# A change to a kernel

A Trainium2 kernel in Tile. Each change is traced through the code before it is run; then its result is given, and at the end why.

## The inputs

From the reference program:

~~~python
D_MODEL = 1024
BATCH = 1
SEQ = 512
DEPTH = 2
DA_HEADS = 4
DA_QK_DIM = 64
DA_V_DIM = 2 * DA_QK_DIM
DA_ROT_DIM = DA_QK_DIM // 4
ROPE_THETA = 500000.0
Q_BLOCK = 128
RET_HEADS = 4
RET_QK_DIM = 32
RET_V_DIM = 2 * RET_QK_DIM
RET_THETA = 10000.0
RET_CHUNK = 128
POOL_GROUPS = 4
POOL_DIM = 64
POOL_WINDOWS = (2, 4, 8, 16)
DA_WIDTH = DA_HEADS * DA_V_DIM
RET_WIDTH = RET_HEADS * RET_V_DIM
POOL_WIDTH = POOL_GROUPS * POOL_DIM
MIX_WIDTH = DA_WIDTH + RET_WIDTH + POOL_WIDTH
SPLIT_SIZES = (DA_HEADS * 2 * DA_QK_DIM, DA_HEADS * 2 * DA_QK_DIM, DA_WIDTH,
               RET_HEADS * RET_QK_DIM, RET_HEADS * RET_QK_DIM, RET_WIDTH, RET_WIDTH,
               POOL_WIDTH)
IN_WIDTH = 2560
D_FF = 2816
CONV_WIDTH = 3
EPS = 1e-6
N_META = 16
GRID_W = 64
GLA_HEADS = 4
GLA_DK = 64
GLA_DV = 128
GLA_KEY = GLA_HEADS * GLA_DK
GLA_VAL = GLA_HEADS * GLA_DV
GLA_RANK = 16
GLA_TAU = 16.0
CHUNK = 64
ATT_HEADS = 8
ATT_KV_HEADS = 2
HEAD_DIM = 64
ATT_Q = ATT_HEADS * HEAD_DIM
def setup_inputs(seed=0):
    out = dict(first_inputs(seed))
    for name, value in second_inputs(seed + 1).items():
        if name != "x":
            out[name + "_2"] = value
    return out
def setup_inputs(seed=0):
    import zlib
    import numpy as np
    out = dict(_drawn_inputs(seed))
    spreads = {}
    factors = {'meta_tokens_2': 3.312,
     'norm_gains_2': 4.562,
     'gla_b2_2': 5.688,
     'gla_gn_2': 8.0,
     'q_norm_2': 8.0,
     'k_norm_2': 8.0,
     'b_merge_2': 8.0,
     'final_norm_2': 2.731}
    for name, (base, spread) in spreads.items():
        noise = np.random.default_rng([zlib.crc32(name.encode()), seed]).standard_normal(out[name].shape)
        drawn = base * np.exp(spread * noise) if base else spread * noise
        out[name] = __import__('jax').numpy.asarray(drawn.astype(out[name].dtype))
    for name, factor in factors.items():
        out[name] = (out[name] * factor).astype(out[name].dtype)
    return out
~~~

## The kernel

This version passes the check below. Parts that the changes do not touch are left out, as marked.

~~~python
import math
from contextlib import ExitStack
import numpy as np
import concourse.bacc as bacc
import concourse.bass as bass
import concourse.tile as tile
from concourse import mybir
from concourse._compat import with_exitstack
from concourse.bass_utils import run_bass_kernel_spmd
F32 = mybir.dt.float32
F32R = mybir.dt.float32r
BF16 = mybir.dt.bfloat16
I32 = mybir.dt.int32
AF = mybir.ActivationFunctionType
ALU = mybir.AluOpType
AX = mybir.AxisListType
PSUM = bass.MemoryType.PSUM
D = 1024
NX = 512
NMETA = 16
T2 = NX + NMETA
NK = 8
DFF = 2816
NF = DFF // 128
L = 2
EPS = 1e-6
LAM_INIT = [0.8 - 0.6 * math.exp(-0.3 * l) for l in range(L)]
V1 = 213
V2 = 48
SW8 = [i + 8 if i < 8 else (i - 8 if i < 16 else i) for i in range(32)]
SW16 = [(i + 16) % 32 for i in range(32)]
NSLOT = 63
FA = (1.5, 0.8)
FQ = 4.0
LAG = 2
PO = ()
PR = 0
NR = 5
FRL = 1.5
FRN = 2.0
VG = 3
RG = 10
FG = (2.5, 1.0)
FR = 0.0
WB = {"raw": 3, "whi": 5, "wlo": 5}
ORD = "f A0 B0 C1 D1 f E2 F2 G3"
VQ = 1
UO = ((0, 1, 2, 3),) * 3 + ((3, 2, 1, 0),)
FD = (1.3, 1.3, 1.3, 1.3, 1.3, 1.3)
MID = 4
class Net:
    def __init__(self, ctx, tc, d):
        nc = self.nc = tc.nc
        self.tc = tc
        self.d = d
        self.n = 0
        self.xp = ctx.enter_context(tc.tile_pool(name="xp", bufs=1))
        self.cp = ctx.enter_context(tc.tile_pool(name="cp", bufs=1))
        self.sp = ctx.enter_context(tc.tile_pool(name="sp", bufs=NSLOT))
        self.mp = ctx.enter_context(tc.tile_pool(name="mp", bufs=24))
        self.qp = ctx.enter_context(tc.tile_pool(name="qp", bufs=8))
        self.wp = ctx.enter_context(tc.tile_pool(name="wp", bufs=4))
        self.pstack = ctx.enter_context(ExitStack())
        self.block = 0
        self.filler = iter(())
        self.got = {}
        self.cst = self.cp.tile([128, 144], F32, name="cst")
        self.v2 = self.cp.tile([128, 2 * V2 + 8], F32, name="v2")
        self.v1 = self.slot("v1")
        self.xt = [self.xp.tile([128, T2], F32, name=f"xt{k}") for k in range(NK)]
        nc.scalar.dma_start(self.v1[:, : 2 * V1], d["vec1"])
        nc.gpsimd.dma_start(self.cst, d["cst"])
        nc.scalar.dma_start(self.v2, d["vec2"])
        self.pre = []
        self.ident = self.cst[:, 0:128]
        self.c1024 = self.cst[:, 128:129]
        self.c128 = self.cst[:, 129:130]
        self.hm64 = self.cst[:, 130:132]
    def begin(self, srcs, T, g):
        nc = self.nc
        self.pre = [self.wload(s) for s in srcs]
        for k in range(NK):
            nc.sync.dma_start(self.xt[k][:, :NX], self.d["x"][k])
        for k in range(NK):
            nc.gpsimd.dma_start(self.xt[k][:, NX:T2], self.d["meta"][k])
        c = slice(0, T)
        xs = [self.xsplit(k, g(k), c) for k in range(NK)]
        for k in range(NK):
            self.sumsq(k, self.xt[k][:, c], c)
        return xs
    def nm(self, s):
        self.n += 1
        return f"{s}_{self.n}"
    def slot(self, name, dt=F32):
        return self.sp.tile([128, T2], dt, tag="s", name=self.nm(name))
    def small(self, name, dt=F32):
        return self.mp.tile([128, 32], dt, tag="m", name=self.nm(name))
    def sq128(self, name):
        return self.qp.tile([128, 128], F32, tag="q", name=self.nm(name))
    def psum(self, block):
        if block == self.block:
            return
        self.pstack.close()
        self.block = block
        mk = lambda n, b: self.pstack.enter_context(self.tc.tile_pool(name=n, bufs=b, space=PSUM))
        if block == 1:
            self.psF, self.psA = mk("psF", 2), mk("psA", 4)
        else:
            self.psP = mk("psP", 3)
        self.psS = mk(f"psS{block}", 2)
    def P(self, name):
        return self.psP.tile([128, 2, 512], F32, tag="P", name=self.nm(name))
    def S(self, name):
        return self.psS.tile([128, 512], F32, tag="S", name=self.nm(name))
    def F(self, name):
        return self.psF.tile([128, 512], F32, tag="F", name=self.nm(name))
    def A(self, name):
        return self.psA.tile([128, 512], F32, tag="A", name=self.nm(name))
    @staticmethod
    def flat(p):
        return p.rearrange("p a b -> p (a b)")[:, 256 : 256 + T2]
    def fill(self, us):
        while us > 0:
            c = next(self.filler, None)
            if c is None:
                return
            us -= c
    def need(self, *keys):
        for k in keys:
            while k not in self.got:
                if next(self.filler, None) is None and k not in self.got:
                    raise KeyError(k)
        r = [self.got.pop(k) for k in keys]
        return r if len(r) > 1 else r[0]
    def drain(self):
        for _ in self.filler:
            pass
    def wload(self, src):
        if self.pre:
            return self.pre.pop(0)
        nc = self.nc
        n = src.shape[-1]
        tile_ = lambda name, dt: self.wp.tile([128, 1024], dt, tag=name, name=self.nm(name), bufs=WB[name])
        raw = tile_("raw", F32)
        nc.sync.dma_start(raw[:, :n], src)
        hi, lo = tile_("whi", F32R), tile_("wlo", F32R)
        nc.scalar.activation(hi[:, :n], raw[:, :n], AF.Copy)
        nc.vector.tensor_tensor(out=lo[:, :n], in0=raw[:, :n], in1=hi[:, :n], op=ALU.subtract)
        return hi, lo
    def split(self, a, name):
        nc = self.nc
        T = a.shape[-1]
        h = self.slot(name + "h", F32R)
        l = self.slot(name + "l", F32R)
        nc.scalar.activation(h[:, :T], a, AF.Copy)
        nc.vector.tensor_tensor(out=l[:, :T], in0=a, in1=h[:, :T], op=ALU.subtract)
        return h, l
    def mm3(self, ps, w, wc, xs, T, first, last, M=128, halves=(0, 1)):
        nc = self.nc
        wh, wl = w
        xh, xl = xs
        whole = T == NX and len(halves) == 2
        for i, (a, b) in enumerate(((wh, xh), (wh, xl), (wl, xh))):
            st, sp = first and i == 0, last and i == 2
            lh = a[:, wc : wc + M]
            if whole:
                nc.tensor.matmul(ps[:M, :], lhsT=lh, rhs=b[:, :NX], start=st, stop=sp)
                continue
            for h in halves:
                c = slice(0, 256) if h == 0 else slice(256, T)
                if T == NX:
                    o = ps[:M, c]
                else:
                    o = ps[:M, 0, 256:512] if h == 0 else ps[:M, 1, 0 : T - 256]
                nc.tensor.matmul(o, lhsT=lh, rhs=b[:, c], start=st, stop=sp)
    def outs(self, n, T, name="g", tag=None):
        if self.block == 1:
            ps = [(tag or self.A)(name) for _ in range(n)]
            return [(p, p) for p in ps]
        ps = [self.P(name) for _ in range(n)]
        return [(p[:, 0, :], p[:, 0, :]) if T == NX else (p, self.flat(p)) for p in ps]
    def group(self, srcs, xs, T, ps, halves=((0, 1),), r=None):
        ws = [self.wload(c) for c in srcs]
        rb = None
        for hv in halves:
            for k in range(NK):
                for w, o in zip(ws, ps):
                    self.mm3(o[0], w, k * 128, xs[k], T, k == 0, k == NK - 1, halves=hv)
                if r is not None and hv is halves[-1] and k == MID:
                    rb = self.stats2(r, T)
        return rb
    def job(self, key, srcs, xs, T, evac, M=128):
        us = (6 * 0.113 if T == T2 else 3 * 0.216)
        res = []
        for i, src in enumerate(srcs):
            w = self.wload(src)
            p = self.outs(1, T, tag=self.block == 1 and self.F)[0]
            for k in range(NK):
                self.mm3(p[0], w, k * M, xs[k], T, k == 0, k == NK - 1, M)
                yield us
            res.append(evac(i, p[1]))
        self.got[key] = res[0] if len(res) == 1 else res
    def xsplit(self, k, g, c=slice(0, NX), dst=None):
        if g is None:
            return None
        nc = self.nc
        x = self.xt[k][:, c]
        h, l = dst or (self.slot("xh", F32R), self.slot("xl", F32R))
        nc.scalar.activation(h[:, c], x, AF.Copy, scale=g)
        nc.vector.scalar_tensor_tensor(out=l[:, c], in0=x, scalar=g, in1=h[:, c], op0=ALU.mult, op1=ALU.subtract)
        return h, l
    def sumsq(self, k, src, c):
        nc = self.nc
        if k == 0:
            if c.start == 0:
                self.acc = self.slot("acc")
            nc.scalar.activation(self.acc[:, c], src, AF.Square)
        else:
            sq = self.slot("sq")
            nc.scalar.activation(sq[:, c], src, AF.Square)
            nc.vector.tensor_tensor(out=self.acc[:, c], in0=self.acc[:, c], in1=sq[:, c], op=ALU.add)
    def finish(self, k, T, g):
        c = slice(0, T)
        r = self.xsplit(k, g, c)
        self.sumsq(k, self.xt[k][:, c], c)
        return r
    def compact(self, sq, blocks, col, ps, off=0, stride=1):
        nc = self.nc
        w = col.shape[-1]
        for b in blocks:
            n = 128 if b < 4 else NMETA
            c = off + b * stride
            nc.tensor.matmul(ps[:n, c : c + w], lhsT=sq[:, b * 128 : b * 128 + n], rhs=col, start=True, stop=True)
    def rsqrt(self, ps, blocks, w, f=None, scale=None):
        nc = self.nc
        meta = 4 in blocks
        a0, n = w * blocks[0], w * (blocks[-1] + 1)
        m0 = 4 * w
        t = self.small("rs_t")
        if meta:
            nc.gpsimd.memset(t[:, m0:n], 1.0)
        parts = [(128, blocks[0], min(blocks[-1] + 1, 4))] + ([(NMETA, 4, 5)] if meta else [])
        for p, b0, b1 in parts:
            o, i = t[:p, w * b0 : w * b1], ps[:p, w * b0 : w * b1]
            if f is not None:
                ft = f[:p, b0:b1].unsqueeze(2).to_broadcast([p, b1 - b0, w])
                o3, i3 = (v.rearrange("p (b w) -> p b w", w=w) for v in (o, i))
                nc.vector.tensor_tensor(out=o3, in0=i3, in1=ft, op=ALU.mult)
                i = o
            if scale is None:
                nc.vector.tensor_scalar(out=o, in0=i, scalar1=EPS, scalar2=None, op0=ALU.add)
            else:
                nc.vector.tensor_scalar(out=o, in0=i, scalar1=scale, scalar2=EPS, op0=ALU.mult, op1=ALU.add)
        ty = self.small("rs_y")
        t, y, a, b = t[:, a0:n], ty[:, a0:n], self.small("rs_a")[:, a0:n], self.small("rs_b")[:, a0:n]
        nc.vector.tensor_scalar(
            out=a.bitcast(I32), in0=t.bitcast(I32), scalar1=1, scalar2=None, op0=ALU.logical_shift_right
        )
# ... lines 259 to 269 left out
    def bcast(self, r, blocks, o, heads=1, stride=None, off=0, base=0):
        nc = self.nc
        stride = stride or heads
        m = 128 // heads
        for b in blocks:
            n = 128 if b < 4 else NMETA
            c = off + b * stride
            t0 = 128 * b - base
            for h in range(heads):
                nc.tensor.matmul(
                    o[m * h : m * h + m, t0 : t0 + n], lhsT=r[:n, c + h : c + h + 1].to_broadcast([n, m]),
                    rhs=self.ident[:n, :n], start=True, stop=True,
                )
    def bc_ps(self, T):
        return self.S("bc") if T == NX else self.flat(self.P("bc"))
    def stats(self, T):
        ps = self.S("ssq")
        bl = range(4 if T == NX else 5)
        self.compact(self.acc, bl, self.c1024, ps)
        return self.rsqrt(ps, bl, 1)
    def stats2(self, r, T):
        rb = self.slot("rbc")
        for bl in (range(4),) if T == NX else (range(4), (4,)):
            bc = self.S("bc")
            t0 = 128 * bl[0]
            n = min(T - t0, NX)
            self.bcast(r, bl, bc, base=t0)
            self.nc.scalar.copy(rb[:, t0 : t0 + n], bc[:, :n])
        return rb
    def mul_r(self, ps, rb, name):
        T = ps.shape[-1]
        t = self.slot(name)
        self.nc.vector.tensor_tensor(out=t[:, :T], in0=ps, in1=rb[:, :T], op=ALU.mult)
        return t
    def rope(self, t, C, Sn, mask, T, name, pool=None):
        nc = self.nc
        s = self.slot(name + "s")
        nc.vector.stream_shuffle(out=s[:, :T], in_=t[:, :T], mask=mask)
        o = self.slot(name)
        (pool or nc.vector).tensor_tensor(out=o[:, :T], in0=t[:, :T], in1=C[:, :T], op=ALU.mult)
        nc.vector.tensor_tensor(out=s[:, :T], in0=s[:, :T], in1=Sn[:, :T], op=ALU.mult)
        nc.vector.tensor_tensor(out=o[:, :T], in0=o[:, :T], in1=s[:, :T], op=ALU.add)
        return o
    def load(self, name, src, n):
        t = self.slot(name)
        self.nc.gpsimd.dma_start(t[: src.shape[0], :n], src)
        return t
    def c1(self, l, off):
        return lambda k: self.v1[:, l * V1 + off + k : l * V1 + off + k + 1]
    def evac_y(self, m, ps, c, gcol, y=None):
        nc = self.nc
        y = y or self.slot("y")
        self.sumsq(m, ps, c)
        nc.scalar.activation(y[:, c], ps, AF.Copy, scale=gcol(m))
        return y
    def out1(self, srcs, ks, ins, ys, gcol, next_g, tn):
# ... lines 326 to 329 left out
        H = (slice(0, 256), slice(256, NX))
# ... lines 331 to 362 left out
    def mixer1(self, l, xs):
        nc, d = self.nc, self.d
        wi = d["w_in"]
        T = NX
        B4 = range(4)
        V = slice(0, NX)
# ... lines 369 to 384 left out
        else:
            rb = self.group([wi[l, 0], wi[l, 1], wi[l, 4]], xs, T, ps[:3], halves=((0,), (1,)), r=r)
        r8 = self.small("r8")
        nc.vector.tensor_scalar(out=r8[:, 0:4], in0=r[:, 0:4], scalar1=0.125, scalar2=None, op0=ALU.mult)
        nc.vector.tensor_scalar(out=r8[:, 4:8], in0=r[:, 0:4], scalar1=-0.125, scalar2=None, op0=ALU.mult)
# ... lines 390 to 392 left out
        def job_vr():
            wv = [self.wload(d["w_vr"][l, c]) for c in range(2)]
            vr = [self.slot("vr") for _ in range(2)]
            for b in B4:
# ... lines 397 to 409 left out
                for j in range(2 * (b % 2)):
                    c = slice(256 * j, 256 * j + 256)
                    nc.scalar.activation(vr[b // 2][:, c], pv[:, c], AF.Copy, scale=r[:, b - 1 + j : b + j])
            self.got["vr"] = vr
        def job_u1():
            w = self.wload(wi[l, 5])
            p = self.A("u1")
            for k in range(NK):
                self.mm3(p, w, k * 128, xs[k], T, k == 0, k == NK - 1)
                yield 0.65
            self.got["u1"] = p
        def evac_g(i, p):
            g = self.mul_r(p, rb, "gr")
            nc.scalar.activation(g[:, V], g[:, V], AF.Silu)
            return g
        def job_vda():
# ... lines 426 to 439 left out
            for b in B4:
                nc.scalar.activation(vda[b][:, V], pv[b], AF.Copy, scale=r[:, b : b + 1])
            self.got["vda"] = vda
        PE_ = lambda m: nc.gpsimd if m in PO else nc.vector
# ... lines 444 to 464 left out
        def jobs():
            yield from job_u1()
            yield from job_vr()
            for h in range(5):
                if h == VG:
                    yield from self.job("g", [wi[l, 2], wi[l, 3]], xs, T, evac_g)
                if h == VQ:
                    yield from job_vda()
                if h == 4:
                    break
                yield from self.job(("qk", h), [wi[l, 6 + 2 * h], wi[l, 7 + 2 * h]], xs, T, evac_qk)
        self.filler = jobs()
        def pool_half(i, p):
# ... lines 478 to 492 left out
            for hf in range(2):
# ... lines 494 to 498 left out
                )
                tmp = self.small("pt")
                nc.vector.tensor_tensor(out=tmp[a, :16], in0=s[a, 16:32], in1=rec[a, c0 : c0 + 16], op=ALU.mult)
                nc.vector.tensor_tensor(out=pl[a, :16], in0=tmp[a, :16], in1=u[a, 16:32], op=ALU.subtract)
            return pl
        def pool_out(i, pl):
            py = self.S("py")
            nc.tensor.matmul(py, lhsT=pw[:, 128 * i : 128 * i + 128], rhs=pl[:, V], start=True, stop=True)
            yp = self.slot("yp")
            nc.scalar.activation(yp[:, V], py, AF.Copy, scale=self.c1(l, 35)(i))
            return self.split(yp[:, V], "op")
        qr = self.rope(self.mul_r(ps[0][1], rb, "qr"), crt, srt, SW16, T, "qrr")
# ... lines 511 to 513 left out
        vr = self.need("vr")
        self.fill(FR)
        po = [self.A("or") for _ in range(2)]
        osl = []
# ... lines 518 to 532 left out
        for i in range(2):
            for j in range(4):
                n = NX - 128 * j
                ph = []
                for hh in range(2):
# ... lines 538 to 545 left out
                    ph.append(p)
                self.fill(FRL)
                if pend:
                    ret_pv(*pend.pop())
                pend.append((i, j, ph))
            if i == 0:
                o_pool.append(pool_out(0, pl0))
                pl1 = pool_half(1, u1)
        self.fill(FRL)
        ret_pv(*pend.pop())
        o_pool.append(pool_out(1, pl1))
        def ret_norm(i):
# ... lines 558 to 562 left out
            nc.scalar.activation(sq[:, V], os[:, V], AF.Square)
            self.fill(FRN)
            va = self.S("va")
            self.compact(sq, B4, self.hm64, va, 0, 2)
            rv = self.rsqrt(va, B4, 2)
            self.fill(FRN)
            bc = self.S("bcr")
            self.bcast(rv, B4, bc, heads=2)
# ... lines 571 to 575 left out
        def ret_gate():
            gs = self.need("g")
            for i, os in enumerate(o_ret):
                nc.vector.tensor_tensor(out=os[:, V], in0=os[:, V], in1=gs[i][:, V], op=ALU.mult)
                o_ret[i] = mixl[4 + i] = self.split(os[:, V], "ore")
        mbf = self.cp.tile([128, 128], BF16, name=self.nm("mbf"), tag="mbf")
        ibf = self.cp.tile([128, 128], BF16, name=self.nm("ibf"), tag="ibf")
        nc.vector.tensor_copy(mbf, msk[:, :128])
        nc.vector.tensor_copy(ibf, self.ident)
        ls = self.small("ls")
        for i in range(2):
            pr = self.slot("lp")
# ... lines 588 to 590 left out
            nc.vector.reduce_sum(out=ls[:, i : i + 1], in_=pr[:, :64], axis=AX.X)
        nc.scalar.activation(ls[:, :2], ls[:, :2], AF.Exp)
        nlam = self.small("nlam")
        nc.vector.tensor_tensor(out=nlam[:, :1], in0=ls[:, 1:2], in1=ls[:, 0:1], op=ALU.subtract)
        nc.vector.tensor_scalar(
# ... lines 596 to 606 left out
        def s1(h, i):
            if i == UO[h][0]:
                qk[h] = self.need(("qk", h))
                dr[h] = self.small("dr")
            qh, kh = qk[h]
            n = 128 * (i + 1)
            qb = slice(n - 128, n)
            st = self.small("dst")
            scs = []
            for m in range(2):
# ... lines 617 to 624 left out
        def sB(h, i, st, scs):
# ... lines 626 to 630 left out
            for m in range(2):
                nc.scalar.activation(
                    p[m][:, :n], scs[m][:, :n], AF.Exp, scale=r8[:, i : i + 1], bias=st[:, 2 + m : 3 + m],
                    accum_out=st[:, 4 + m : 5 + m],
                )
# ... lines 636 to 644 left out
        def s2(h, i, p):
            n = 128 * (i + 1)
            tr = self.S("dtr")
            for j in range(i + 1):
                nc.tensor.transpose(tr[:, 128 * j : 128 * j + 128], p[:, 128 * j : 128 * j + 128], self.ident)
            return tr
        def sD(h, i, tr):
            n = 128 * (i + 1)
            at = self.slot("dat")
            nc.scalar.copy(at[:, :n], tr[:, :n])
            return at
        od = {}
        def s3(h, i, at):
            if i == UO[h][0]:
                od[h] = self.S("od"), self.small("dss")
            o, ss = od[h]
            c = slice(128 * i, 128 * i + 128)
            for j in range(i + 1):
                nc.tensor.matmul(
                    o[:, c], lhsT=at[:, 128 * j : 128 * j + 128], rhs=vda[j][:, 128 * h : 128 * h + 128],
                    start=j == 0, stop=j == i,
                )
        def s4(h, i):
# ... lines 668 to 673 left out
            for _ in range(2):
                nc.vector.tensor_tensor(out=ss[:, 0:4], in0=ss[:, 0:4], in1=r1, op=ALU.mult)
            rv = self.rsqrt(ss, B4, 1, scale=1.0 / 128)
            nc.vector.tensor_tensor(out=rv[:, 0:4], in0=rv[:, 0:4], in1=r1, op=ALU.mult)
            os = self.slot("dos")
# ... lines 679 to 683 left out
        def fin2(os):
            tr = self.S("dto")
            for b in B4:
                c = slice(128 * b, 128 * b + 128)
                nc.tensor.transpose(tr[:, c], os[:, c], self.ident)
            h, l = self.slot("odh", F32R), self.slot("odl", F32R)
            g = nlam[:, 1:2]
            nc.scalar.activation(h[:, V], tr, AF.Copy, scale=g)
            nc.vector.scalar_tensor_tensor(
                out=l[:, V], in0=tr, scalar=g, in1=h[:, V], op0=ALU.mult, op1=ALU.subtract
            )
            o_da.append((h, l))
        mixl = {6: o_pool[0], 7: o_pool[1]}
        wouts = {}
        def wo_group(ms, tag):
            p = self.outs(len(ms), T, "wo", tag)
            w = [self.wload(d["w_out"][l, m]) for m in ms]
            wouts[ms] = (p, w)
            for n, k in enumerate(worder[:7]):
                while len(o_da) <= k if k < 4 else k not in mixl:
                    yield 1e9
                src = o_da[k] if k < 4 else mixl[k]
                for j in range(len(ms)):
                    self.mm3(p[j][0], w[j], 128 * k, src, T, n == 0, False)
                    yield 0.65
        def tail_jobs(t):
            yield from t
            yield from wo_group((0, 1), self.F)
        self.filler = tail_jobs(self.filler)
        q4 = []
        N = 16
# ... lines 715 to 736 left out
        for n in range(N + 5):
            if n == RG:
                ret_gate()
            for o in ORD.split():
                if o == "f":
                    self.fill(FD[n // 4])
                else:
                    step(o[0], n - int(o[1]))
        while q4:
            fin2(q4.pop(0)[1])
        self.fill(1e8)
        for _ in wo_group((2, 3), self.A):
            pass
# ... lines 750 to 766 left out
    def mlp1(self, l, xs, next_g, tn):
        nc, d = self.nc, self.d
        V = slice(0, NX)
# ... lines 770 to 773 left out
        def conv(m):
            cs = []
            for c, u in zip((m, m + NF), pend[m]):
                o = self.slot("cc")
                nc.scalar.activation(o[:, V], u[:, 16:T2], AF.Identity, scale=w2(c), bias=cb(c))
                for s, w in ((15, w1), (14, w0)):
                    nc.vector.scalar_tensor_tensor(
# ... lines 781 to 825 left out
    def down(self, srcs, acts, T, p):
        for c in range(3):
            w = self.wload(srcs[c])
            for k in range(8 * c, min(8 * c + 8, NF)):
                self.mm3(p[0], w, 128 * (k % 8), acts[k], T, k == 0, k == NF - 1)
    def c2(self, l, off):
        return lambda k: self.v2[:, l * V2 + off + k : l * V2 + off + k + 1]
    def ffn2(self, l, f, xs, next_g, out=None):
        nc, d = self.nc, self.d
        T = NX if (l, f) == (L - 1, 1) else T2
# ... lines 836 to 902 left out
    def finals(self, out, rb, c):
        nc = self.nc
        for k in range(NK):
            y = self.slot("fy")
            nc.vector.scalar_tensor_tensor(
                out=y[:, c], in0=self.xt[k][:, c], scalar=self.v2[:, 2 * V2 + k : 2 * V2 + k + 1],
                in1=rb[:, c], op0=ALU.mult, op1=ALU.mult,
            )
            (nc.sync if k % 2 else nc.scalar).dma_start(out[k][:, c], y[:, c])
    def mixer2(self, l, xs, next_g):
        nc, d = self.nc, self.d
        last = l == L - 1
        T = T2
        TO = NX if last else T2
        B5 = range(5)
        BO = range(4 if last else 5)
        self.psum(2)
        w2 = d["w_in2"]
        PERM = lambda b: (128, b * 128) if b < 4 else (NMETA, NX)
        ropc = self.load("ropc", d["rope_ax"][0], T)
        rops = self.load("rops", d["rope_ax"][1], T)
        ps = self.outs(2, T)
        r = self.stats(T)
        rb = self.group([w2[l, 0], w2[l, 1]], xs, T, ps, r=r)
        r2 = self.small("r2")
        nc.gpsimd.memset(r2[:, 4:5], 1.0)
        nc.vector.tensor_tensor(out=r2[:, 0:4], in0=r[:, 0:4], in1=r[:, 0:4], op=ALU.mult)
        nc.vector.tensor_tensor(out=r2[:NMETA, 4:5], in0=r[:NMETA, 4:5], in1=r[:NMETA, 4:5], op=ALU.mult)
        qc, qs = self.slot("qc"), self.slot("qs")
        vc = self.c2(l, 28)
        nc.vector.tensor_scalar_mul(qc, ropc, vc(0))
        nc.vector.tensor_scalar_mul(qs, rops, vc(1))
        nc.vector.tensor_scalar_mul(ropc, ropc, vc(2))
        nc.vector.tensor_scalar_mul(rops, rops, vc(3))
        def to_tok(t, blocks):
            p = self.P("tt")
            for b in blocks:
                n, t0 = PERM(b)
                o = p[:, 0, t0 : t0 + 128] if b < 4 else p[:n, 1, :128]
                nc.tensor.transpose(o, t[:, t0 : t0 + n], self.ident)
            return p
        va = [self.slot("va") for _ in range(4)]
        vam = self.slot("vam")
        def evac_t(name):
            return lambda i, p: self.mul_r(p, rb, name)
        def evac_raw(i, p):
            t = self.slot("qx")
            nc.scalar.copy(t, p)
            return t
        def evac_lr(i, p):
            lr = self.slot("lr")
            nc.vector.tensor_tensor(out=lr[:32], in0=p[:32], in1=rb[:32], op=ALU.mult)
            nc.gpsimd.memset(lr[32:33, :], 1.0)
            return lr
        def put_v(h, t):
            p = to_tok(t, B5)
            for b in range(4):
                nc.scalar.copy(va[b][:, 128 * h : 128 * h + 128], p[:, 0, 128 * b : 128 * b + 128])
            nc.scalar.copy(vam[:NMETA, 128 * h : 128 * h + 128], p[:NMETA, 1, :128])
        def gate(i, m):
            g = self.need(("g", i, m))
            nc.scalar.activation(g[:, :TO], g[:, :TO], AF.Sigmoid, bias=self.c2(l, 32 + 8 * i)(m))
            return g
        def jobs():
            for j in range(1, 4):
                yield from self.job(("q", j), [w2[l, 2 + j]], xs, T, evac_raw)
            yield from self.job("lr", [d["w_lr"][l]], xs, T, evac_lr, M=32)
            for i in range(2):
                yield from self.job(("qa", i), [w2[l, 6 + i]], xs, T, evac_t("qa"))
                yield from self.job(("ka", i), [w2[l, 8 + i]], xs, T, evac_t("ka"))
            pend = None
            for h in range(4):
                yield from self.job("tva", [w2[l, 10 + h]], xs, T, evac_t("tva"))
                if pend:
                    put_v(*pend)
                    yield 0.6
                pend = (h, self.got.pop("tva"))
            yield from self.job(("r", 0), [w2[l, 14]], xs, TO, evac_t("ra"))
            put_v(*pend)
            self.got["v"] = True
            for h in range(1, 4):
                yield from self.job(("r", h), [w2[l, 14 + h]], xs, TO, evac_t("ra"))
            for i in (1, 0):
                for m in range(NK):
                    yield from self.job(("g", i, m), [w2[l, 18 + 8 * i + m]], xs, TO, evac_t("gg"))
            for m in range(NK):
                p = self.outs(1, TO, "pb")[0]
                w = self.wload(d["w_pab"][l, m][:, 512:])
                for k in range(4):
                    self.mm3(p[0], w, 128 * k, o_b[k], TO, k == 0, k == 3)
                    yield 0.68
                g = gate(1, m)
                nc.vector.tensor_tensor(out=g[:, :TO], in0=p[1], in1=g[:, :TO], op=ALU.mult)
                self.got[("pb", m)] = g
        self.filler = jobs()
        def qk_norm(t, name):
            sq = self.slot("qsq")
            nc.scalar.activation(sq, t, AF.Square)
            vs = self.S("qva")
            self.compact(sq, B5, self.hm64, vs, 0, 2)
            rv = self.rsqrt(vs, B5, 2, r2)
            for p, b0, b1 in ((128, 0, 4), (NMETA, 4, 5)):
                o = rv[:p, 2 * b0 : 2 * b1].rearrange("p (b w) -> p b w", w=2)
                nc.vector.tensor_tensor(
                    out=o, in0=o, in1=r[:p, b0:b1].unsqueeze(2).to_broadcast([p, b1 - b0, 2]), op=ALU.mult
                )
            return rv
        def q_ready(j, t):
            rv = qk_norm(t, "q")
            sc = self.small("qsc")
            nc.vector.tensor_scalar(out=sc[:, 0:8], in0=rv[:, 0:8], scalar1=0.125, scalar2=None, op0=ALU.mult)
            nc.vector.tensor_scalar(out=sc[:, 8:16], in0=rv[:, 0:8], scalar1=-0.125, scalar2=None, op0=ALU.mult)
            q = self.rope(t, qc, qs, SW16, T, "qxr")
            if not last:
                bc = self.S("bcm")
                self.bcast(rv, (4,), bc, heads=2, base=NX)
                nc.vector.tensor_tensor(out=mq32[:, 16 * j : 16 * j + 16], in0=q[:, NX:T2], in1=bc[:, :NMETA], op=ALU.mult)
            return q, sc
        tv = self.mul_r(ps[1][1], rb, "tv")
        k_raw = self.slot("kraw")
        nc.scalar.copy(k_raw, ps[0][1])
        t = self.filler
        self.filler = self.job(("q", 0), [w2[l, 2]], xs, T, evac_raw)
        rk = qk_norm(k_raw, "k")
        self.fill(3.0)
        bc = self.bc_ps(T)
        self.bcast(rk, B5, bc, heads=2)
        nc.vector.tensor_tensor(out=k_raw, in0=k_raw, in1=bc, op=ALU.mult)
        kx = self.rope(k_raw, ropc, rops, SW16, T, "kxr")
        self.drain()
        self.filler = t
        mq32 = None if last else self.sq128("mq32")
        qx = {0: q_ready(0, self.need(("q", 0)))}
        p = to_tok(tv, B5)
        vb, vbm = self.slot("vb"), self.sq128("vbm")
        nc.scalar.copy(vb[:, :NX], p[:, 0, :])
        nc.scalar.copy(vbm[:NMETA, :], p[:NMETA, 1, :128])
        self.fill(FQ)
        kst = []
        for hf in range(2):
            a, o = slice(64 * hf, 64 * hf + 64), slice(64 - 64 * hf, 128 - 64 * hf)
            kh, kl = self.slot("kh", F32R), self.slot("kl", F32R)
            nc.scalar.activation(kh[a], kx[a], AF.Copy)
            nc.vector.tensor_tensor(out=kl[a], in0=kx[a], in1=kh[a], op=ALU.subtract)
            nc.scalar.activation(kh[o], kx[a], AF.Copy)
            nc.scalar.activation(kl[o], kl[a], AF.Copy)
            kst.append((kh, kl))
        zero = self.sq128("zero")
        nc.gpsimd.memset(zero, 0.0)
        def q_stack(q):
            res = []
            for hf in range(2):
                a, o = slice(64 * hf, 64 * hf + 64), slice(64 - 64 * hf, 128 - 64 * hf)
                s = self.slot("qst", F32R)
                nc.scalar.activation(s[a], q[a], AF.Copy)
                nc.vector.tensor_tensor(out=s[o], in0=q[a], in1=s[a], op=ALU.subtract)
                res.append(s)
            return res
        def s1(sc, terms):
            for jj, kc in ((0, slice(0, 256)), (1, slice(256, T2))):
                o = sc[:, 0, 256:512] if jj == 0 else sc[:, 1, 0 : T2 - 256]
                ops = [(q, kk) for q, hf in terms for kk in kst[hf]]
                for i, (q, kk) in enumerate(ops):
                    nc.tensor.matmul(o, lhsT=q, rhs=kk[:, kc], start=i == 0, stop=i == len(ops) - 1)
        def softmax(sc, scale, nscale):
            st = self.small("st")
            f = self.flat(sc)
            nc.vector.reduce_max(out=st[:, 0:1], in_=f, axis=AX.X)
            nc.vector.tensor_scalar(out=st[:, 1:2], in0=st[:, 0:1], scalar1=nscale, scalar2=None, op0=ALU.mult)
            p = self.slot("pp")
            nc.scalar.activation(p, f, AF.Exp, scale=scale, bias=st[:, 1:2], accum_out=st[:, 2:3])
            nc.vector.reciprocal(out=st[:, 3:4], in_=st[:, 2:3])
            nc.vector.tensor_scalar_mul(p, p, st[:, 3:4])
            return sc, p
        def s2(sc, p):
            tr = self.S("ptr")
            for b in range(4):
                nc.tensor.transpose(tr[:, 128 * b : 128 * b + 128], p[:, 128 * b : 128 * b + 128], self.ident)
            trm = sc[:NMETA, 1, 384:512]
            nc.tensor.transpose(trm, p[:, NX:T2], self.ident)
            pt, ptm = self.slot("pt"), self.sq128("ptm")
            nc.scalar.copy(pt[:, :NX], tr)
            nc.scalar.copy(ptm[:NMETA, :], trm)
            return pt, ptm
        def s3(o, ptp, n=128):
            for b in range(5):
                for hf in range(2):
                    a = slice(64 * hf, 64 * hf + 64)
                    pt, ptm = ptp[hf]
                    c = slice(0, 128) if n == 128 else a
                    lh = vb[:, 128 * b + 64 * hf : 128 * b + 64 * hf + 64] if b < 4 else vbm[:NMETA, a]
                    rh = pt[:, 128 * b + c.start : 128 * b + c.stop] if b < 4 else ptm[:NMETA, c]
                    nc.tensor.matmul(o[a], lhsT=lh, rhs=rh, start=b == 0, stop=b == 4)
        o_b = []
        def evac_o(j, o):
            h, lo = self.slot("obh", F32R), self.slot("obl", F32R)
            nc.scalar.activation(h[:, :NX], o, AF.Copy)
            nc.vector.tensor_tensor(out=lo[:, :NX], in0=o, in1=h[:, :NX], op=ALU.subtract)
            o_b.append((h, lo))
        units = [(j, i, hf) for j in range(4) for i in range(4) for hf in range(2)]
        if not last:
            units.append("meta")
        N = len(units)
        scs, pts = {}, {}
        o_ps = None
        for n in range(N + 4):
            if n < N:
                u = units[n]
                if u == "meta":
                    ops = []
                    for hf in range(2):
                        a, o = slice(64 * hf, 64 * hf + 64), slice(64 - 64 * hf, 128 - 64 * hf)
                        t = self.slot("mq", F32R)
                        nc.vector.tensor_copy(t[:, :128], zero)
                        nc.scalar.activation(t[a, a], mq32[a, :64], AF.Copy)
                        nc.vector.tensor_tensor(out=t[o, a], in0=mq32[a, :64], in1=t[a, a], op=ALU.subtract)
                        ops.append((t[:, :128], hf))
                    scl = 0.125, -0.125
                else:
                    j, i, hf = u
                    if i == 0 and hf == 0:
                        st2 = q_stack(qx[j][0])
                    ops = [(st2[hf][:, 128 * i : 128 * i + 128], hf)]
                    c = 2 * i + hf
                    scl = qx[j][1][:, c : c + 1], qx[j][1][:, 8 + c : 9 + c]
                sc = self.P("sc")
                s1(sc, ops)
                scs[n] = softmax(sc, *scl)
                if u != "meta" and u[1:] == (1, 1) and j < 3:
                    qx[j + 1] = q_ready(j + 1, self.need(("q", j + 1)))
            if 0 <= n - 1 < N:
                pts[n - 1] = s2(*scs.pop(n - 1))
            self.fill(FA[0])
            m = n - 2
            if 0 <= m < N:
                u = units[m]
                if u == "meta":
                    om = self.S("om")
                    pt = pts.pop(m)
                    s3(om[:, :64], (pt, pt), 64)
                elif u[2] == 1:
                    j, i, _ = u
                    if i == 0:
                        o_ps = self.S("oa")
                    s3(o_ps[:, 128 * i : 128 * i + 128], (pts.pop(m - 1), pts.pop(m)))
                    if i == 3:
                        evac_o(j, o_ps)
            self.fill(FA[1])
        if not last:
            for j in range(4):
                h, lo = o_b[j]
                om_j = om[:, 16 * j : 16 * j + 16]
                nc.scalar.activation(h[:, NX:T2], om_j, AF.Copy)
                nc.vector.tensor_tensor(out=lo[:, NX:T2], in0=om_j, in1=h[:, NX:T2], op=ALU.subtract)
        cm = self.load("cm", d["gla_cm"], 288)
        w2b = self.load("w2b", d["gla_w2b"][l], 512)
        gmsk = self.slot("gmsk", I32)
        nc.gpsimd.dma_start(gmsk[:, :256], d["gla_mask"])
        lr = self.need("lr")
        gt, ab = [], []
        for b in B5:
            n, t0 = PERM(b)
            pg = self.S("pg")
            nc.tensor.matmul(pg[:n], lhsT=lr[:33, t0 : t0 + n], rhs=w2b[:33, :512], start=True, stop=True)
            g, e = self.slot("gt"), self.slot("ge")
            nc.scalar.activation(e[:n, :512], pg[:n], AF.Abs)
            nc.vector.tensor_tensor(out=g[:n, :512], in0=pg[:n], in1=e[:n, :512], op=ALU.subtract)
            gt.append(g)
            ab.append(e)
            self.fill(0.7)
        for b in B5:
            n, _ = PERM(b)
            nc.scalar.activation(ab[b][:n, :512], ab[b][:n, :512], AF.Exp, scale=-1.0)
        for b in B5:
            n, _ = PERM(b)
            nc.scalar.activation(ab[b][:n, :512], ab[b][:n, :512], AF.Ln, bias=1.0)
            nc.vector.scalar_tensor_tensor(
                out=gt[b][:n, :512], in0=gt[b][:n, :512], scalar=0.5, in1=ab[b][:n, :512], op0=ALU.mult, op1=ALU.subtract
            )
        self.fill(8.0)
        qa = [self.need(("qa", i)) for i in range(2)]
        ka = [self.need(("ka", i)) for i in range(2)]
        self.need("v")
        def v_of(b, h):
            return va[b][:, 128 * h : 128 * h + 128] if b < 4 else vam[:NMETA, 128 * h : 128 * h + 128]
        qd, kd, sm = {}, {}, {}
        seqs = [[4, 0, 1, 2, 3], [3, 2, 1, 0] if last else [3, 2, 1, 0, 4]]
        def g1(f, dr):
            ap = self.P("ga")
            af = ap.rearrange("p a b -> p (a b)")
            fc = slice(dr * 256 + f * 128, dr * 256 + f * 128 + 128)
            for b in B5:
                n, t0 = PERM(b)
                cmx = cm[:, 128 * dr : 128 * dr + 128] if b < 4 else cm[:NMETA, 256 + 16 * dr : 272 + 16 * dr]
                nc.tensor.matmul(af[:, t0 : t0 + n], lhsT=gt[b][:n, fc], rhs=cmx, start=True, stop=True)
            em = self.small("em")
            blocks = lambda t, o: t[:, :NX].rearrange("p (b t) -> p b t", b=4)[:, :, o : o + 1].rearrange("p b t -> p (b t)")
            mid, mid4 = 63 + dr, NX + 7 + dr
            nc.scalar.activation(em[:, 0:4], blocks(af, mid), AF.Exp)
            nc.scalar.activation(em[:, 4:5], af[:, mid4 : mid4 + 1], AF.Exp)
            E, Ei = self.slot("E"), self.slot("Ei")
            for e, s in ((Ei, -1.0), (E, 1.0)):
                nc.scalar.activation(e, af[:, :T2], AF.Exp, scale=s)
                nc.vector.memset(blocks(e, mid), 1.0)
                nc.vector.memset(e[:, mid4 : mid4 + 1], 1.0)
            nc.vector.tensor_tensor(out=Ei, in0=ka[f], in1=Ei, op=ALU.mult)
            e0 = 0 if dr else 127
            nc.vector.tensor_copy(em[:, 8:12], blocks(E, e0))
            em0 = NX if dr else T2 - 1
            nc.vector.tensor_copy(em[:, 12:13], E[:, em0 : em0 + 1])
            nc.vector.scalar_tensor_tensor(out=E, in0=qa[f], scalar=0.125, in1=E, op0=ALU.mult, op1=ALU.mult)
            qd[f, dr], kd[f, dr] = E, Ei
            return f, dr, em
        def g2(f, dr, em):
            bl = sorted(seqs[dr][:-1])
            p = to_tok(kd[f, dr], bl)
            tk, tkm = self.slot("kt"), None
            full = [b for b in bl if b < 4]
            c = slice(128 * full[0], 128 * full[-1] + 128)
            nc.scalar.copy(tk[:, c], p[:, 0, c])
            if 4 in bl:
                tkm = self.sq128("ktm")
                nc.scalar.copy(tkm[:NMETA, :], p[:NMETA, 1, :128])
            return f, dr, em, bl, tk, tkm
        def g3(f, dr, em, bl, tk, tkm):
            kv = self.P("kv")
            for b in bl:
                n = PERM(b)[0]
                for hh in range(2):
                    a = slice(64 * hh, 64 * hh + 64)
                    lh = tk[:, 128 * b + 64 * hh : 128 * b + 64 * hh + 64] if b < 4 else tkm[:NMETA, a]
                    o = kv[a, 0, 128 * b : 128 * b + 128] if b < 4 else kv[a, 1, :128]
                    nc.tensor.matmul(o, lhsT=lh, rhs=v_of(b, 2 * f + hh), start=True, stop=True)
            smt = self.slot("sm")
            smm = self.sq128("smm") if 4 in seqs[dr][1:] else None
            prev = None
            for c, nx in zip(seqs[dr], seqs[dr][1:]):
                kvb = kv[:, 0, 128 * c : 128 * c + 128] if c < 4 else kv[:, 1, :128]
                dst = smt[:, 128 * nx : 128 * nx + 128] if nx < 4 else smm
                if prev is not None:
                    nc.vector.tensor_tensor(out=dst, in0=prev, in1=kvb, op=ALU.add)
                    kvb = dst
                nc.vector.tensor_scalar(
                    out=dst, in0=kvb, scalar1=em[:, 8 + c : 9 + c], scalar2=em[:, nx : nx + 1],
                    op0=ALU.mult, op1=ALU.mult,
                )
                prev = dst
                sm[f, dr, nx] = dst
        combos = [(f, dr) for f in range(2) for dr in range(2)]
        a1, a2 = [], []
        for n in range(6):
            if n < 4:
                a1.append(g1(*combos[n]))
            self.fill(1.5)
            if 0 <= n - 1 < 4:
                a2.append(g2(*a1[n - 1]))
            self.fill(1.0)
            if 0 <= n - 2 < 4:
                g3(*a2[n - 2])
            self.fill(1.0)
        att = {}
        for b in BO:
            n, t0 = PERM(b)
            sc = self.P("gsc")
            for dr in range(2):
                for h in range(4):
                    f, hh = h // 2, h % 2
                    a = slice(64 * hh, 64 * hh + 64)
# ... lines 1271 to 1276 left out
            for dr in range(2):
                A = self.slot("A")
# ... lines 1279 to 1286 left out
            att[b] = A
            self.fill(1.0)
        gos, o_a = {}, []
        def g4(h):
            f, a = h // 2, slice(64 * (h % 2), 64 * (h % 2) + 64)
            op = self.P("go")
            o = lambda b: op[:, 0, 128 * b : 128 * b + 128] if b < 4 else op[:NMETA, 1, :128]
            ss = self.small("gss")
            for b in BO:
                n, t0 = PERM(b)
# ... lines 1297 to 1303 left out
            for b in BO:
                n = PERM(b)[0]
                nc.scalar.activation(self.sq128("gsq")[:n], o(b), AF.Square, accum_out=ss[:n, b : b + 1])
            rv = self.rsqrt(ss, BO, 1, scale=1.0 / 128)
            s = self.slot("gos")
            nc.vector.tensor_tensor(
# ... lines 1310 to 1331 left out
        for h in range(5):
            if h < 4:
                gos[h] = g4(h)
            self.fill(FG[0])
            if h:
                g5(h - 1, *gos.pop(h - 1))
            self.fill(FG[1])
        ys = []
        for m in range(NK):
# ... lines 1341 to 1363 left out
    def final(self, out):
        self.finals(out, self.stats2(self.stats(NX), NX), slice(0, NX))
ALL = ("m1", 0), ("f1", 0), ("m1", 1), ("f1", 1), ("f2", 0, 0), ("m2", 0), ("f2", 0, 1), ("f2", 1, 0), ("m2", 1), ("f2", 1, 1), ("end",)
# ... lines 1367 to 1407 left out
def fcol(v):
    return np.ascontiguousarray(np.asarray(v).reshape(-1, 128).T)
def chunks(w):
    *b, K, M = w.shape
    nb = len(b)
    w = w.reshape(*b, K // 128, 128, M // 128, 128)
    w = w.transpose(*range(nb), nb + 2, nb + 1, nb, nb + 3)
    return np.ascontiguousarray(w.reshape(*b, M // 128, 128, K))
def constants():
# ... lines 1417 to 1429 left out
    def table(rot, width, theta, reps):
        inv = f(theta) ** (-np.arange(0, rot, 2, dtype=f) / f(rot))
        ang = (pos[:, None] * inv[None, :].astype(f)).astype(f)
        cs, sn = np.cos(ang).astype(f).T, np.sin(ang).astype(f).T
        h = rot // 2
        C = np.ones((width, NX), f)
        S = np.zeros((width, NX), f)
        C[:h], C[h:rot] = cs, cs
        S[:h], S[h:rot] = -sn, sn
        return np.stack([np.tile(C, (reps, 1)), np.tile(S, (reps, 1))])
    c["rope_da"] = table(16, 64, 500000.0, 2)
    c["rope_ret"] = table(32, 32, 10000.0, 4)
    log_g = np.log(1.0 - 2.0 ** (-5.0 - np.arange(4)))
    dif = np.arange(NX)[None, :] - np.arange(128)[:, None]
# ... lines 1444 to 1457 left out
    colp = np.tile(np.arange(64), NX // 64).astype(f)
    C = np.ones((64, T2), f)
    S = np.zeros((64, T2), f)
# ... lines 1461 to 1465 left out
    c["rope_ax"] = np.stack([np.tile(C, (2, 1)), np.tile(S, (2, 1))])
# ... lines 1467 to 1551 left out
def kernel(**inputs):
    arrays = layout(inputs)
    nc = bacc.Bacc("TRN2", target_bir_lowering=False, num_devices=1)
    d = {
        n: nc.dram_tensor(n, v.shape, mybir.dt.from_np(v.dtype), kind="ExternalInput").ap()
        for n, v in arrays.items()
    }
    out = nc.dram_tensor("out", (NK, 128, NX), F32, kind="ExternalOutput").ap()
# ... lines 1560 to 1566 left out
~~~

## The check

Each version is built for the chip and then run in the instruction-level simulator with its race detector on. The run must end, and the outputs must be finite and agree with the reference within bounds. A version can fail by a data race, a semaphore race, a deadlock, NaN or inf, wrong values, a read of memory that it has not written, or a refusal by the build. The simulator fills memory that was never written with NaN and refuses most reads of bytes that still belong to an earlier tile. Tile gives a tile its slot at its first write; tiles of one tag take their slots in the order in which the code first writes them, while other ready work may be reordered; a deadlock over slots is found when the kernel is built.

## Change 1, to the kernel above

~~~diff
--- before.py
+++ after.py
@@ -30,11 +30,12 @@
 SW8 = [i + 8 if i < 8 else (i - 8 if i < 16 else i) for i in range(32)]
 SW16 = [(i + 16) % 32 for i in range(32)]
 NSLOT = 63
-FA = (1.5, 0.8)
-FQ = 4.0
+FA = (1.5, 0.8), (1.5, 0.8)
+FQ = 4.0, 4.0
 LAG = 2
 PO = ()
 PR = 0
+NO = 2
 NR = 5
 FRL = 1.5
 FRN = 2.0
@@ -135,6 +136,8 @@
     def drain(self):
         for _ in self.filler:
             pass
+    def table(self, f, r):
+        self.nc.scalar.activation(self.small("tab")[:1, :1], r[:1, :1], f, scale=0.0)
     def wload(self, src):
         if self.pre:
             return self.pre.pop(0)
@@ -1024,6 +1027,7 @@
         t = self.filler
         self.filler = self.job(("q", 0), [w2[l, 2]], xs, T, evac_raw)
         rk = qk_norm(k_raw, "k")
+        self.table(AF.Exp, rk)
         self.fill(3.0)
         bc = self.bc_ps(T)
         self.bcast(rk, B5, bc, heads=2)
@@ -1037,7 +1041,7 @@
         vb, vbm = self.slot("vb"), self.sq128("vbm")
         nc.scalar.copy(vb[:, :NX], p[:, 0, :])
         nc.scalar.copy(vbm[:NMETA, :], p[:NMETA, 1, :128])
-        self.fill(FQ)
+        self.fill(FQ[l])
         kst = []
         for hf in range(2):
             a, o = slice(64 * hf, 64 * hf + 64), slice(64 - 64 * hf, 128 - 64 * hf)
@@ -1132,7 +1136,7 @@
                     qx[j + 1] = q_ready(j + 1, self.need(("q", j + 1)))
             if 0 <= n - 1 < N:
                 pts[n - 1] = s2(*scs.pop(n - 1))
-            self.fill(FA[0])
+            self.fill(FA[l][0])
             m = n - 2
             if 0 <= m < N:
                 u = units[m]
@@ -1147,7 +1151,7 @@
                     s3(o_ps[:, 128 * i : 128 * i + 128], (pts.pop(m - 1), pts.pop(m)))
                     if i == 3:
                         evac_o(j, o_ps)
-            self.fill(FA[1])
+            self.fill(FA[l][1])
         if not last:
             for j in range(4):
                 h, lo = o_b[j]
~~~

### Trace

1. The diff, hunk by hunk.
 - Constants: `FA` goes from a pair to a pair of pairs, `FQ` from a float to a pair, and `NO = 2` is new.
 - `Net.table(f, r)`: a new method with one ScalarE ACTIVATE, reading `r[:1, :1]` and writing a fresh `small("tab")`, pool `mp`, tag `m`, shape [128, 32] F32, 24 slots.
 - `mixer2`: `self.table(AF.Exp, rk)` between `rk = qk_norm(k_raw, "k")` and `self.fill(3.0)`.
 - `mixer2`: `self.fill(FQ)` becomes `self.fill(FQ[l])`.
 - `mixer2`: `self.fill(FA[0])` becomes `self.fill(FA[l][0])`, and `self.fill(FA[1])` becomes `self.fill(FA[l][1])`.
 No PSUM bank, hand-written semaphore or DMA is touched.

2. The constants. `FA = (1.5, 0.8), (1.5, 0.8)` parses as a tuple of two tuples. For `l = 0`, `FA[0][0]` is 1.5 and `FA[0][1]` is 0.8; for `l = 1`, the same. `FQ[0]` and `FQ[1]` are both 4.0. `mixer2` is run as `("m2", 0)` and `("m2", 1)`, so `l` stays in 0..1 and no index leaves the tuple.
 Does `l` keep that meaning inside `mixer2` at the uses? It is the parameter `mixer2(self, l, xs, next_g)`. The printed locals there are named `last`, `lr`, `lo`, `h`, `kl` and so on; `split` binds an `l` of its own in another function, and `fin2`, which does `h, l = self.slot("odh", F32R), ...`, belongs to `mixer1`. In `evac_o` the low half is `lo`. So `FA[l]` indexes with the layer number.

3. Old uses of the names. In `fill(self, us)` the test `while us > 0` would raise a TypeError if a tuple arrived. Every printed use of `FA` and `FQ` is in `mixer2` and is converted: one `FQ`, one `FA[0]`, one `FA[1]`. The other fills use `FG`, `FD`, `FRL`, `FRN` and `FR`, all unchanged. Some lines of `mixer1`, `ffn2` and `mlp1` are left out; nothing printed places `FA` or `FQ` there. `NO` is read by no printed line. With values unchanged, each `fill` pulls the same number of generator steps as before: for `FA[l][0] = 1.5`, steps of `us = 6 * 0.113 = 0.678` are taken while the rest is positive, so 1.5, 0.822, 0.144 gives three steps, then -0.534 ends it. The order of the matmuls in the code is therefore that of the earlier version.

4. The name `table`. `constants()` defines a local function `table(rot, width, theta, reps)`, whose calls are plain `table(16, 64, ...)`. The new one is an attribute of `Net`, reached as `self.table`. No scope is shared, and `Net.__init__` sets no `self.table`. No clash.

5. The read of `rk`. Who writes `rk[0, 0]`, and is it before the ACTIVATE? `qk_norm` does `rv = self.rsqrt(vs, B5, 2, r2)`, with body lines of `rsqrt` partly left out, and then, for `p, b0, b1 = 128, 0, 4`, `o = rv[:p, 0:8]` with `nc.vector.tensor_tensor(out=o, in0=o, ...)`. That write covers partition 0, column 0, and it is in code order before the call. The second trip writes `rv[:16, 8:10]`, which the new read does not touch. The later `self.bcast(rk, B5, bc, heads=2)` reads `rk[:128, 0:1]` at its first trip, so the same element is already a live operand under the same name. The read-after-write between VectorE and ScalarE goes through a tile, whose dependencies are tracked and given semaphores automatically. Closed by `out=o`.

6. The operands. The call is `activation(out, in, f, scale=0.0)` with out [1, 1] F32 in SBUF and in [1, 1] F32 in SBUF, both starting at partition 0. The Trainium skill's ScalarE page gives `func(scale * in + bias)` with scale and bias as immediates; the code already uses `AF.Exp` with an immediate scale and no bias (`scale=-1.0`). With scale 0.0 the argument is 0 for a finite `rk`, so the value written is about 1. Can `0 * rk` be NaN? Only if `rk` is infinite or NaN, and `rk` multiplies `k_raw` in the passing path through `bcast`, so such a value would already reach the keys. It is the inverse root of a mean square plus `EPS`, times `r`, hence finite. No NaN arises here.

7. The slot of `tab`. The tile has one access, its write, so its release depends on that ACTIVATE alone and nothing later holds it. The question is whether a 24-slot pool can be full when it is first written. Live small tiles at that point are `r`, `r2`, `rk`, plus the temporaries of the just finished `rsqrt` (`rs_t`, `rs_y`, `rs_a`, `rs_b`, one of them perhaps being `rk` itself): under ten. The filler at this stage is the `q` job, whose `evac_raw` takes a `slot`, not a `small`.
 Could the extra tile shift a rotation so that a long-lived one is wanted back? `r2` lives until `q_ready(3, ...)`. Before that the softmax units for j = 0 to 2 each make an `st`, far more than 24 tiles, so slots must come from whatever is free rather than from a strict ring; the extra transient tile returns to that free pool. The 1 x 1 write leaves the remaining bytes of `tab` unwritten, and no line reads `tab`, so those bytes are never fetched. The next owner of the slot waits for the release.

8. Neighbours on ScalarE. Before it is the Square of `qk_norm`, and after it come the `wload` Copies and `evac_raw` copies pulled by `fill(3.0)` and `drain`. The ScalarE queue is FIFO, so if the ACTIVATE is placed there, later copies wait until `rk` is done. Does anything that produces `rk` wait for those later copies? `rk` needs `sq` (ScalarE, earlier), the `compact` matmuls into `vs` (TensorE, earlier in code), the GpSimd memset in `rsqrt`, then VectorE work on `rv`, with `r` and `r2` ready. None needs a weight or an evacuation of the `q` job. The new edge points only backward in code order, so no cycle forms among the data dependencies alone; the slot of `tab` is step 7's matter.

9. Activation tables. The extra Exp changes which table set is active. The skill states that the back end puts a load before each activation that needs one, so later Square, Copy and Exp calls still find their function. No value changes.

10. PSUM and space. No PSUM tile is added; `mp` keeps its 24 slots of 128 bytes a partition, so SBUF use is unchanged. Writes in PSUM keep their code order by step 3.

11. Weighing. The fills have equal numbers, so the schedule source is unchanged apart from one dead 1 x 1 Exp. The riskiest new access is the read of `rk[:1, :1]`, closed by the `out=o` multiply in `qk_norm` over partitions 0 to 127 and columns 0 to 7. The slot of `tab` is freed at once. The remaining doubt is a use of `FA` or `FQ` in a left-out line, which nothing printed suggests. The forecast is that the version passes.

Verdict before the run: it passes the check (chance of passing: 96 in 100).

### Result

The version passed the check.

## Why change 1 passed

A near version deadlocked:

~~~text
DeadlockException: Deadlock detected!
Tile gg_4333_30028 (needed by I-30029, InstTensorTensor from kernel.py::304) is waiting for a slot of tag 's' of pool 'sp' (bufs=63); all of that tag's slots are held by E_4315_29911, E_4319_29953, E_4331_30013, Ei_4316_29912, Ei_4320_29954, Ei_4332_30014, cm_4280_29755, gg_4191_29275, gg_4204_29344, gg_4215_29399, gg_4233_29487, gg_4244_29552, gg_4255_29607, gg_4263_29660, gg_4270_29707, gg_4275_29740, gg_4295_29803, gg_4303_29857, gg_4308_29890, gg_4321_29965, gmsk_4282_29759, gt_4284_29763, gt_4287_29775, gt_4290_29787, gt_4293_29799, gt_4301_29820, ka_4041_28405, kt_4327_29988, obh_4013_28 [cut]
[cut]
~~~

From that version to this one:

~~~diff
--- before.py
+++ after.py
@@ -31,9 +31,10 @@
 SW16 = [(i + 16) % 32 for i in range(32)]
 NSLOT = 63
-FA = (2.7,.1),(2.7,.1)
+FA = (1.5, 0.8), (1.5, 0.8)
 FQ = 4.0, 4.0
 LAG = 2
 PO = ()
 PR = 0
+NO = 2
 NR = 5
 FRL = 1.5
~~~

The sensitive place is how fast `fill` pulls filler jobs in `mixer2`. The change only indexes that pace by layer: `FA = (1.5, 0.8), (1.5, 0.8)` and `FQ = 4.0, 4.0` keep the old numbers, so the jobs advance as in the passing kernel.

The near version has `(2.7,.1)`. `fill` repeats `us -= c` while `us > 0`. At 0.678 a step both pairs give 5 steps a trip (3+2, 4+1). In the last layer the `r` and `g` jobs use `TO = NX`, so a step is 0.648, and 1.5/0.8 still gives 5 while 2.7/.1 gives 6 (5+1). More `gg` tiles are therefore written early.

Its message names `gg_4333_30028` waiting for tag `s`, `bufs=63`. The holders printed include thirteen `gg`, three `E`/`Ei` pairs and five `gt`. The order of `jobs()` puts every `gg` before the `pb` job that first consumes any of them, and `gt` is read until the fourth `g1`, which is traced later. That this occurs in the third `g1` round of layer 1 is likely, from the three pairs and the 6-step count; the list is cut. The deciding rule is Tile's slot order, from the check's text and the message. `NO` is read by no printed line.

On a chip. No chip run of this version is shown, and a pass in the simulator leaves that open.

The trace in hindsight. The forecast was right. Step 3 decided it: the values are unchanged, so each `fill` pulls the same steps; its 1.5 to -0.534 count is correct. Its list of the other fills is incomplete: `mixer2` also has literal budgets, such as `self.fill(3.0)` and `self.fill(8.0)`, and these are unchanged too. It did not connect that pace to the 63 `s` slots, where the near version deadlocked.

Step 7 is false in "far more than 24 tiles": `q_ready(3, ...)` follows unit (2, 1, 1), so 8 + 8 + 4 = 20 `st` tiles precede it. Its live-tile estimate and step 8's claim about what produces `rk` rest partly on the left-out lines of `rsqrt`; the pass settles that the extra `tab` tile and Exp cause no build deadlock or wrong values in the simulator.

To carry over. When a change touches the `fill` budgets of a kernel with a shared slot pool, recount the steps each budget pulls for every step size. Then check how many filler outputs are held before their first consumer is traced.
